# A change to a kernel

A Trainium2 kernel in raw Bass. Each change is traced through the code before it is run; then its result is given, and at the end why.

## The inputs

From the reference program:

~~~python
D_MODEL = 1024
BATCH = 1
SEQ = 512
DEPTH = 2
N_EVEN = (DEPTH + 1) // 2
N_ODD = DEPTH // 2
RMS_EPS = 1e-6
ROPE_THETA = 10000.0
Q_BLOCK = 128
GRID_W = 64
D_FF = 2816
A_HEADS = 4
A_DH = 64
A_QK = A_HEADS * 2 * A_DH
A_V = A_HEADS * 2 * A_DH
B_HEADS = 8
B_DH = 64
B_W = B_HEADS * B_DH
NA_ROWS = 8
NA_COLS = 16
C_WIDTH = 512
C_BLOCKS = 8
C_BW = C_WIDTH // C_BLOCKS
CONV_W = 4
RG_C = 8.0
D_HEADS = 8
D_NOPE = 64
D_ROPE = 32
D_VDIM = 64
D_Q_RANK = 256
D_KV_RANK = 128
EVEN_IN = 2 * A_QK + A_V + 3 * B_W
EVEN_MIX = A_V + B_W
ODD_IN = 2 * C_WIDTH + D_Q_RANK + D_KV_RANK + D_ROPE
ODD_MIX = C_WIDTH + D_HEADS * D_VDIM
kernel_name = "hybrid_diff_na_rglru_mla_encoder"
~~~

The reference program's inputs, by name, type and shape:

~~~text
x: float32 [1, 512, 1024]
ffn1_norm: float32 [2, 1024]
ffn1_wg: float32 [2, 1024, 2816]
ffn1_wu: float32 [2, 1024, 2816]
ffn1_wd: float32 [2, 2816, 1024]
mix_norm: float32 [2, 1024]
ffn2_norm: float32 [2, 1024]
ffn2_wg: float32 [2, 1024, 2816]
ffn2_wu: float32 [2, 1024, 2816]
ffn2_wd: float32 [2, 2816, 1024]
final_norm: float32 [1024]
ev_w_in: float32 [1, 1024, 3072]
ev_w_out: float32 [1, 1024, 1024]
diff_lam: float32 [1, 4, 64]
diff_subln: float32 [1, 128]
na_rpb: float32 [1, 8, 15, 31]
od_w_in: float32 [1, 1024, 1440]
od_w_out: float32 [1, 1024, 1024]
conv_w: float32 [1, 4, 512]
conv_b: float32 [1, 512]
rg_wa: float32 [1, 2, 8, 64, 64]
rg_ba: float32 [1, 2, 512]
rg_wx: float32 [1, 2, 8, 64, 64]
rg_bx: float32 [1, 2, 512]
rg_lam: float32 [1, 2, 512]
mla_gq: float32 [1, 256]
mla_gkv: float32 [1, 128]
mla_wuq: float32 [1, 256, 768]
mla_wukv: float32 [1, 128, 1024]
~~~

## The kernel

This version passes the check below. Parts that the changes do not touch are left out, as marked.

~~~python
from contextlib import ExitStack
import numpy as np
import concourse.bass as bass
from concourse import mybir
ACT = mybir.ActivationFunctionType
ALU = mybir.AluOpType
AX = mybir.AxisListType.X
F32 = mybir.dt.float32
F32R = mybir.dt.float32r
P = 128
SEQ, D, FF = 512, 1024, 2816
KD = D // P
TT = SEQ // P
NF = FF // P
PAIRS = NF // 2
UNIT = 2048
EPS = 1e-6
GRID_R, GRID_C = 8, 64
WIN = 32
WSTART = (0, 8, 24, 32)
MTYPE = (0, 1, 1, 2)
NEG = -1.0e30
FFN_UNITS = 3 * PAIRS
EVEN_UNITS = 12 + 4
ODD_UNITS = 6 + 3 + 4
U_FFN = (0, FFN_UNITS + EVEN_UNITS, 2 * FFN_UNITS + EVEN_UNITS, 3 * FFN_UNITS + EVEN_UNITS + ODD_UNITS)
# ... lines 27 to 33 stand in the diff
A11, A12, A21, A22 = range(4, 8)
B11, B21, B22 = range(4, 7)
STEPS = ((0, A11, B11), (0, A12, B21), (0, S2, S2), (0, S3, S3), (0, S1, S1), (0, S4, B22), (1, A11, B11),
         (0, A22, S4), (1, S2, S2), (1, A12, B21), (1, S1, S1), (1, S3, S3), (1, S4, B22), (1, A22, S4))
N_STEP = len(STEPS)
def build_trunk(nc, xT, units, gains, consts, colvec, lamvec, rpb, ident_d, perm_d, rope_a, rope_d, masks_d, out):
    ctx = ExitStack()
    with ctx:
        def sem(name):
            return ctx.enter_context(nc.semaphore(name))
        def sb(name, shape, dt=F32, stack=ctx):
            return stack.enter_context(nc.sbuf_tensor(name, shape, dt))
        x = sb("x", [P, KD, SEQ])
        xgh = sb("xgh", [P, KD, SEQ], F32R)
        xgl = sb("xgl", [P, KD, SEQ], F32R)
        raw = sb("raw", [P, 2, UNIT])
        wh = sb("wh", [P, 2, UNIT], F32R)
        wl = sb("wl", [P, 2, UNIT], F32R)
        rB = sb("rB", [P, SEQ])
        sqt = sb("sqt", [P, 2, SEQ])
        std = sqt[:, 0, :]
        acc = sb("acc", [P, SEQ])
        ones = sb("ones", [P, P])
        ident = sb("ident", [P, P])
        gain = sb("gain", [P, 7 * KD])
        cvec = sb("cvec", [P, 48])
        small = sb("small", [P, 88])
        ffn_mem = ExitStack()
        a32 = sb("a32", [P, NF, SEQ], F32, ffn_mem)
        tmh = sb("tmh", [P, 4, 4, HALF], F32R, ffn_mem)
        tml = sb("tml", [P, 4, 4, HALF], F32R, ffn_mem)
        tg = sb("tg", [P, 2, SEQ], F32, ffn_mem)
        sg = sb("sg", [P, 2, SEQ], F32, ffn_mem)
        mc = sb("mc", [P, 2, 3, HALF], F32, ffn_mem)
        sum_mem = ExitStack()
        ws = sb("ws", [P, 4, SEQ], F32, sum_mem)
        sum_mem.close()
        ash = sb("ash", [P, 2, SEQ], F32R, ffn_mem)
        asl = sb("asl", [P, 2, SEQ], F32R, ffn_mem)
        xn = a32[:, 14:22, :]
        tm32 = a32[:, 6:14, :].rearrange("p (t a) (b n) -> p t (a b) n", t=4, b=2)
        ffn_mem.close()
        even_mem = ExitStack()
        oA = sb("oA", [P, 4, SEQ], F32, even_mem)
        relb = sb("relb", [P, 8, 8, 48], F32, even_mem)
        mask = acc[:, 0:3 * WIN].rearrange("p (m c) -> p m c", m=3)
        diff_mem = ExitStack()
        qah = sb("qah", [P, 4, SEQ], F32R, diff_mem)
        qal = sb("qal", [P, 4, SEQ], F32R, diff_mem)
        kah = sb("kah", [P, 4, SEQ], F32R, diff_mem)
        kal = sb("kal", [P, 4, SEQ], F32R, diff_mem)
        vah = sb("vah", [P, TT, 512], F32R, diff_mem)
        val = sb("val", [P, TT, 512], F32R, diff_mem)
        eA = sb("eA", [P, 2, 2, SEQ], F32, diff_mem)
        lamb = eA[:, 0, 0, 0:256]
        lamp = eA[:, 0, 1, 0:128].rearrange("p (a e) -> p a e", a=2)
        aT_mem = ExitStack()
        aTh = sb("aTh", [P, 2, TT, 2 * P], F32R, aT_mem)
        aTl = sb("aTl", [P, 2, TT, 2 * P], F32R, aT_mem)
        aT_mem.close()
        cosA = sb("cosA", [P, SEQ], F32, diff_mem)
        sinA = sb("sinA", [P, SEQ], F32, diff_mem)
        permA = sb("permA", [P, P], F32, diff_mem)
        q32 = sb("q32", [P, 2, SEQ], F32, diff_mem)
        qc = sb("qc", [P, 2, SEQ], F32, diff_mem)
        qs = sb("qs", [P, 2, SEQ], F32, diff_mem)
        diff_mem.close()
        qbh = sb("qbh", [P, 4, SEQ], F32R, even_mem)
        qbl = sb("qbl", [P, 4, SEQ], F32R, even_mem)
        kbh = sb("kbh", [P, 4, SEQ], F32R, even_mem)
        kbl = sb("kbl", [P, 4, SEQ], F32R, even_mem)
        vbh = sb("vbh", [P, TT, 512], F32R, even_mem)
        vbl = sb("vbl", [P, TT, 512], F32R, even_mem)
        pN = sb("pN", [P, 2, 5 * P], F32, even_mem)
        qb_mem = ExitStack()
        qb32 = sb("qb32", [P, 2, SEQ], F32, qb_mem)
        qb_mem.close()
        bTh = sb("bTh", [P, 2, 3, 2 * P], F32R, even_mem)
        bTl = sb("bTl", [P, 2, 3, 2 * P], F32R, even_mem)
        bm = sb("bm", [P, 2, 8, 8, WIN], F32, even_mem)
# ... lines 114 to 171 left out
        w_hi = sem("w_hi")
# ... lines 173 to 175 left out
        w_half = sem("w_half")
# ... lines 177 to 183 left out
        rstd = sem("rstd")
# ... lines 185 to 187 left out
        xn_done = sem("xn_done")
# ... lines 189 to 192 left out
        s_prod = sem("s_prod")
# ... lines 194 to 203 left out
        def split_hi(act, c, p=0, n=UNIT):
            act.wait_ge(raw_in[c % 2], 16 * p + 16 * (c // 2 + 1))
            if c >= 2:
                act.wait_ge(w_half, 4 * p + 2 * (c - 1))
            nc.scalar.activation(wh[:, c % 2, 0:n], raw[:, c % 2, 0:n], ACT.Copy).then_inc(w_hi, 1)
        def split_lo(dve, c, p=0, n=UNIT):
            dve.wait_ge(w_hi, 2 * p + c + 1)
            nc.vector.tensor_tensor(wl[:, c % 2, 0:n], raw[:, c % 2, 0:n], wh[:, c % 2, 0:n].bitcast(F32),
                                    ALU.subtract).then_inc(w_lo, 1)
        def quarter(q):
            return slice(q * UNIT // 4, (q + 1) * UNIT // 4)
        def split_hi_part(act, c, q, nth):
            if q == 0:
                act.wait_ge(raw_in[c % 2], 16 * (c // 2 + 1))
                act.wait_ge(w_half, 2 * (c - 1))
# ... lines 219 to 243 left out
        def block_T2(pe, dsts, c, wait_x, step=256, m_step=P):
            s = c % 2
            for k in range(KD):
                if wait_x is not None:
                    pe.wait_ge(xg_lo, wait_x + k + 1)
                for m in range(2):
# ... lines 250 to 252 left out
                    if k == KD - 1:
                        mm.then_inc(w_half, 1)
                if wait_x is None and k == KD // 2 - 1:
                    mm.then_inc(xg_free, 1)
        def finish_dve(dve, n, scale, last_unit, held=KD, split=None):
            for b in range(KD):
                if b == KD // 2 and split is not None:
                    split_lo(dve, split)
                if b < KD - 1:
                    dve.wait_ge(y_done, 7 * (n - 1) + b + 1)
                else:
                    dve.wait_ge(w_half, 2 * (last_unit + 1))
# ... lines 265 to 268 left out
            for b in range(held, KD) if held < KD else (KD - 1,):
                if n < 6:
                    lo_x(dve, n, b)
        def lo_x(dve, n, b):
            dve.wait_ge(xg_hi, 8 * n + b + 1)
            nc.vector.scalar_tensor_tensor(xgl[:, b, :], x[:, b, :], gain[:, n * KD + b:n * KD + b + 1],
                                           xgh[:, b, :].bitcast(F32), ALU.mult, ALU.subtract).then_inc(xg_lo, 1)
        def finish_act(act, n, last_unit=None, held=KD, split=None):
            for b in range(KD):
                if b == KD // 2 and split is not None:
                    split_hi(act, split)
                if n:
                    act.wait_ge(x_new, 8 * (n - 1) + b + 1)
                else:
                    act.wait_ge(x_in[b // 2], 16)
                if n < 6 and b < held:
                    if b >= 6 and last_unit is not None:
                        act.wait_ge(w_half, 2 * (last_unit + 1))
                    nc.scalar.activation(xgh[:, b, :], x[:, b, :], ACT.Copy,
                                         scale=gain[:, n * KD + b:n * KD + b + 1]).then_inc(xg_hi, 1)
                if b == 0 and n:
                    act.wait_ge(ssum_done, n)
                if b == 1 and n:
                    act.wait_ge(sq_sum, 7 * n)
                if b >= 3:
                    act.wait_ge(sq_sum, 7 * n + b - 2)
                dst = acc[:, :] if b == 0 else sqt[:, b % 2, :]
                nc.scalar.activation(dst, x[:, b, :], ACT.Square).then_inc(sq_done, 1)
            for b in range(held, KD):
                act.wait_ge(w_half, 2 * (last_unit + 1))
                nc.scalar.activation(xgh[:, b, :], x[:, b, :], ACT.Copy,
                                     scale=gain[:, n * KD + b:n * KD + b + 1]).then_inc(xg_hi, 1)
        def finish_pool(pool, n):
            for b in range(1, KD):
                pool.wait_ge(sq_done, 8 * n + b + 1)
                if b >= 2:
                    pool.wait_ge(sq_sum, 7 * n + b - 1)
                nc.gpsimd.tensor_tensor(acc[:, :], acc[:, :], sqt[:, b % 2, :], ALU.add).then_inc(sq_sum, 1)
        def norm_pe(pe, n, bank):
            pe.wait_ge(sq_sum, 7 * (n + 1))
            nc.tensor.matmul(ps[:, bank, :], ones[:, :], acc[:, :], start=True, stop=True).then_inc(ssum_done, 1)
        def norm_act(act, n, bank):
            act.wait_ge(ssum_done, n + 1)
            if n:
                act.wait_ge(rstd, n)
            nc.scalar.activation(std, ps[:, bank, :], ACT.Sqrt, bias=col(C_EPS),
                                 scale=1.0 / D).then_inc(std_done, 1)
        def norm_dve(dve, n):
            dve.wait_ge(std_done, n + 1)
            nc.vector.reciprocal(rB[:, :], std).then_inc(rstd, 1)
        def ffn_up_pe(pe, f, B, n, p):
            c0, c1 = B + 2 * p, B + 2 * p + 1
            pe.wait_ge(w_lo, c0 + 1)
            if p == 0:
                block_T2(pe, (ps[:, 0, :], ps[:, 1, :]), c0, 8 * n, P, 1024)
                norm_pe(pe, n, 4)
            else:
                pe.wait_ge(tg_done, 2 * NS * f + 2 * p)
                for m in range(2):
                    block_T(pe, ps[:, m, :], c0, m, step=P, m_step=1024).then_inc(w_half, 1)
            pe.wait_ge(w_lo, c1 + 1)
            if p:
                pe.wait_ge(a32_done, 22 * f + 2 * p)
            if p < NS - 1:
                for m in range(2):
                    block_T(pe, ps[:, 2 + m, :], c1, m, step=P, m_step=1024).then_inc(w_half, 1)
            else:
                block_T2(pe, (ps[:, 2, :], ps[:, 3, :]), c1, None, P, 1024)
        def slot(buf, B, j):
            q = j % 7
            half = B % 2 if q < 4 else 1 - B % 2
            return buf[:, half, (q % 4) * 512:(q % 4 + 1) * 512]
        def operand(B, j):
            x_, a, _ = STEPS[j]
            return ws[:, a, :] if a < A11 else raw[:, (B + x_) % 2, (a - A11) * 512:(a - A11 + 1) * 512]
        def right(b, k):
            if b < B11:
                return tmh[:, b, k, :], tml[:, b, k, :]
            rows, cols = {B11: (k, slice(0, HALF)), B21: (4 + k, slice(0, HALF)), B22: (4 + k, slice(HALF, SEQ))}[b]
            return xgh[:, rows, cols], xgl[:, rows, cols]
        def left_count(f, r, j):
            return (7 + 12 * RP) * f + 7 + 12 * r + j + 1 - (j >= 7)
        def prod_wait(eng, f, B, r, j):
            if j in (9, 13):
                eng.wait_ge(w_half, 2 * (B + 2 * NS + 2 * r) + (2 if j == 9 else 4))
            else:
                eng.wait_ge(s_prod, 12 * RP * f + 12 * r + j + 1 - (j > 9))
        def prod_pe(pe, f, B, r, j):
            x_, a, b = STEPS[j]
            first = isinstance(r, int) and r == 0
            copies, combs = 6 * RP * f + 6 * r + 3 * x_, 8 * RP * f + 8 * r + 4 * x_
            if a == A22:
                pe.wait_ge(w_lo, B + 2 * NS + 2 * r + x_ + 1)
            elif first and j < 2:
                pe.wait_ge(s_lo, (7 + 12 * RP) * f + 9 + j)
            else:
                pe.wait_ge(s_lo, left_count(f, r, j))
            if a == A11 and not first:
                pe.wait_ge(s_comb, combs - 4)
            if first and j == 0:
                pe.wait_ge(tg_done, 2 * NS * (f + 1))
            if first and j == 3:
                pe.wait_ge(a32_done, 22 * f + 2 * NS)
            if a == S2:
                pe.wait_ge(s_copy, copies + 1)
            if a == S1:
                pe.wait_ge(s_copy, copies + 2)
            if a == A22:
                pe.wait_ge(s_comb, combs + 2)
            bank = 4 * x_ + {A11: 0, S2: 0, S1: 0, A12: 1, S3: 2, A22: 2, S4: 3}[a]
            lh, ll = slot(wh, B, j), slot(wl, B, j)
            for k in range(4):
                mm = three(ps[:, bank, 0:HALF], lh[:, k * P:(k + 1) * P], ll[:, k * P:(k + 1) * P], *right(b, k),
                           k == 0 and a in (A11, A12, S3, S4), k == 3, a in (S2, S1, A22))
            mm.then_inc(*((w_half, 2) if j in (9, 13) else (s_prod, 1)))
        def prods_pe(pe, f, B, r):
            for j in range(N_STEP):
                prod_pe(pe, f, B, r, j)
        def left_hi(act, f, B, r, j):
            x_, a, _ = STEPS[j]
            first = isinstance(r, int) and r == 0
            c = B + 2 * NS + x_
            if j >= 7:
                prod_wait(act, f, B, r, j - 7)
            elif not first:
                prod_wait(act, f, B, r - 1, j + 7)
            else:
                act.wait_ge(w_half, 2 * (B + 2 * NS - (1 if j < 4 else 0)))
            if a < A11:
                act.wait_ge(s_sum, (4 + 8 * RP) * f + 4 + 8 * r + 4 * x_ + a + 1)
            else:
                act.wait_ge(raw_in[c % 2], 16 * r + 16 * (c // 2 + 1))
            ins = nc.scalar.activation(slot(wh, B, j), operand(B, j), ACT.Copy)
            ins.then_inc(w_hi if a == A22 else s_hi, 1)
        def left_lo(dve, f, B, r, j):
            x_, a, _ = STEPS[j]
            first = isinstance(r, int) and r == 0
            if a == A22:
                dve.wait_ge(w_hi, B + 2 * NS + 2 * r + x_ + 1)
            else:
                dve.wait_ge(s_hi, left_count(f, r, j) - (3 if first and j < 4 else 0))
            ins = nc.vector.tensor_tensor(slot(wl, B, j), operand(B, j), slot(wh, B, j).bitcast(F32), ALU.subtract)
            ins.then_inc(w_lo if a == A22 else s_lo, 1)
        def left_sums_pool(pool, f, B, r, x_):
            first = isinstance(r, int) and r == 0
            c = B + 2 * NS + x_
            q = [raw[:, c % 2, i * 512:(i + 1) * 512] for i in range(4)]
            done = (4 + 8 * RP) * f + 4 + 8 * r + 4 * x_
            pool.wait_ge(raw_in[c % 2], 16 * r + 16 * (c // 2 + 1))
            for i, (u, v, op) in enumerate(((q[2], q[3], ALU.add), (ws[:, S1, :], q[0], ALU.subtract),
                                            (q[0], q[2], ALU.subtract), (q[1], ws[:, S2, :], ALU.subtract))):
                if x_:
                    pool.wait_ge(s_lo, left_count(f, r, (4, 2, 3, 5)[i]) - (3 if first and i in (1, 2) else 0))
                elif not first:
                    pool.wait_ge(s_lo, left_count(f, r - 1, (10, 8, 11, 12)[i]))
                if i in (1, 3):
                    pool.wait_ge(s_sum, done + i)
                nc.gpsimd.tensor_tensor(ws[:, i, :], u, v, op).then_inc(s_sum, 1)
        def copy_act(act, f, B, r, j):
            x_, a, _ = STEPS[j]
            prod_wait(act, f, B, r, j)
            nc.scalar.activation(mc[:, x_, (A11, S2, S1).index(a), :], ps[:, 4 * x_, 0:HALF],
                                 ACT.Copy).then_inc(s_copy, 1)
        def silu_act(act, f, r, m):
            act.wait_ge(s_comb, 8 * RP * f + 8 * r + 3 + m)
            act.wait_ge(a32_done, 22 * f + 2 * NS + 2 * r - 1 + m)
            nc.scalar.activation(sg[:, m, :], tg[:, m, :], ACT.Silu).then_inc(silu_done, 1)
        def comb_dve(dve, f, B, r, x_, i):
            j = ((1, 4, 5, 7), (9, 11, 12, 13))[x_][i]
            m, cols = ((0, slice(0, HALF)), (1, slice(HALF, SEQ)), (0, slice(HALF, SEQ)), (1, slice(0, HALF)))[i]
            bank, part = ((1, 0), (2, 2), (3, 2), (2, 1))[i]
            prod_wait(dve, f, B, r, j)
            dve.wait_ge(s_copy, 6 * RP * f + 6 * r + 3 * x_ + (1, 3, 3, 3)[i])
            if x_ == 0:
                if i == 0:
                    dve.wait_ge(silu_done, 22 * f + 2 * NS + 2 * r)
                dst = tg[:, m, cols]
            else:
                dst = a32[:, bass.ds(2 * NS + 2 * r + m, 1), cols]
            nc.vector.tensor_tensor(dst, ps[:, 4 * x_ + bank, 0:HALF], mc[:, x_, part, :], ALU.add).then_inc(s_comb, 1)
        def a_dve(dve, f, r, m):
            dve.wait_ge(s_comb, 8 * RP * f + 8 * r + 7 + m)
# ... lines 451 to 464 stand in the diff
                    left_hi(act, f, B, r_next, j + 6 - N_STEP)
        def prods_dve(dve, f, B, r, r_next, c_down=None):
            for j in range(N_STEP):
                i = {1: (0, 0), 4: (0, 1), 5: (0, 2), 7: (0, 3), 9: (1, 0), 11: (1, 1), 12: (1, 2), 13: (1, 3)}.get(j)
                if i is not None:
                    comb_dve(dve, f, B, r, *i)
                if j >= 12:
                    a_dve(dve, f, r, j - 12)
                if j + 5 < N_STEP:
# ... lines 474 to 480 stand in the diff
            done = (4 + 8 * RP) * f
            for i, (dst, u, v) in enumerate(((0, b[1], b[0]), (2, b[3], b[1]), (1, b[3], tm32[:, 0]), (3, b[2], tm32[:, 1]))):
                if i < 2:
                    pool.wait_ge(xn_done, 8 * f + 4 * (i + 1))
                else:
                    pool.wait_ge(s_sum, done + 2 * i - 3)
                nc.gpsimd.tensor_tensor(tm32[:, dst], u, v, ALU.subtract).then_inc(s_sum, 1)
        def right_part(i):
            rows, cols = ((slice(0, 4), slice(0, HALF)), (slice(4, 8), slice(0, HALF)), (slice(4, 8), slice(HALF, SEQ)))[i]
            return xgh[:, rows, cols], xgl[:, rows, cols], xn[:, rows, cols]
        def sums_hi(act, f, t):
            act.wait_ge(s_sum, (4 + 8 * RP) * f + (1, 3, 3, 4)[t])
            nc.scalar.activation(tmh[:, t], tm32[:, t], ACT.Copy).then_inc(s_hi, 1)
        def sums_lo(dve, f, t):
            dve.wait_ge(s_hi, (7 + 12 * RP) * f + t + 1)
            nc.vector.tensor_tensor(tml[:, t], tm32[:, t], tmh[:, t].bitcast(F32), ALU.subtract).then_inc(s_lo, 1)
        def right_hi(act, f, B, i):
            if i == 0:
                act.wait_ge(xg_free, f + 1)
            else:
                act.wait_ge(w_half, 2 * (B + 2 * NS))
            h, _, x32 = right_part(i)
            nc.scalar.activation(h, x32, ACT.Copy).then_inc(s_hi, 1)
        def right_lo(dve, f, i):
            dve.wait_ge(s_hi, (7 + 12 * RP) * f + 9 + i)
            h, l, x32 = right_part(i)
            nc.vector.tensor_tensor(l, x32, h.bitcast(F32), ALU.subtract).then_inc(s_lo, 1)
        def a_part(i, k2):
            return (ash[:, k2, :], asl[:, k2, :]) if i % 2 == 0 else (tmh[:, 0, 2 * k2:2 * k2 + 2, :], tml[:, 0, 2 * k2:2 * k2 + 2, :])
        def a_tile(i, k2, j=0):
            a = a32[:, bass.ds(2 * i + 4 * j + k2, 1), :]
            return a if i % 2 == 0 else a.rearrange("p o (a b) -> p (o a) b", a=2)
        def a_hi_act(act, f, i, j=0):
            for k2 in range(2):
                act.wait_ge(a32_done, 22 * f + 2 * i + 4 * j + k2 + 1)
                if i == 0 and k2 == 0 and isinstance(j, int):
                    act.wait_ge(s_lo, left_count(f, RP - 1, 12))
                nc.scalar.activation(a_part(i, k2)[0], a_tile(i, k2, j), ACT.Copy).then_inc(a_hi, 1)
        def a_lo_dve(dve, f, i, j=0):
            for k2 in range(2):
                dve.wait_ge(a_hi, 22 * f + 2 * i + 4 * j + k2 + 1)
                h, l = a_part(i, k2)
                nc.vector.tensor_tensor(l, a_tile(i, k2, j), h.bitcast(F32), ALU.subtract).then_inc(a_lo, 1)
        def down_pe(pe, f, c, i, j=0):
            s = c % 2
            pe.wait_ge(w_lo, 2 * j + c + 1)
            pe.wait_ge(a_lo, 22 * f + 2 * i + 4 * j + 2)
            for k2 in range(2):
                for b in range(KD):
                    if i == 0 and k2 == 0 and isinstance(j, int) and b in (0, 4):
                        pe.wait_ge(s_comb, 8 * RP * (f + 1) - (0 if b else 4))
                    o = k2 * D + b * P
                    mm = three(ps[:, b, :], wh[:, s, o:o + P], wl[:, s, o:o + P], *a_part(i, k2),
                               i == 0 and isinstance(j, int) and k2 == 0, False)
                mm.then_inc(w_half, 1)
        def down_last_pe(pe, c, src):
            s = c % 2
            pe.wait_ge(w_lo, c + 1)
            for b in range(KD):
                for k2 in range(2):
                    o = k2 * D + b * P
                    mm = three(ps[:, b, :], wh[:, s, o:o + P], wl[:, s, o:o + P], *src(k2), False, k2 == 1)
                if b < KD - 1:
                    mm.then_inc(y_done, 1)
                else:
                    mm.then_inc(w_half, 2)
        def ffn_pe(pe, f, B, n):
            for p in range(NS):
                ffn_up_pe(pe, f, B, n, p)
            prods_pe(pe, f, B, 0)
            with pe.Fori(1, RP) as r:
                prods_pe(pe, f, B, r)
            c = B + 2 * PAIRS
            down_pe(pe, f, c, 0)
            with pe.Fori(0, (PAIRS - 3) // 2) as j:
                for t in (1, 2):
                    down_pe(pe, f, c + t, t, j)
            down_pe(pe, f, c + 9, 9)
            pe.wait_ge(a_lo, 22 * (f + 1))
            down_last_pe(pe, c + 10, lambda k2: a_part(10, k2))
        def ffn_act(act, f, B, n, last):
            for p in range(NS):
                split_hi(act, B + 2 * p + 1)
                if p == 0:
                    norm_act(act, n, 4)
                for m in range(2):
                    act.wait_ge(tg_done, 2 * NS * f + 2 * p + m + 1)
# ... lines 568 to 575 stand in the diff
            right_hi(act, f, B, 1)
            right_hi(act, f, B, 2)
            left_hi(act, f, B, 0, 4)
            left_hi(act, f, B, 0, 5)
# ... lines 580 to 589 stand in the diff
                    a_hi_act(act, f, t, j)
            if not last:
# ... lines 592 to 616 stand in the diff
                for m in range(2):
                    dve.wait_ge(w_half, 2 * (B + 2 * p + 1) + m + 1)
# ... lines 619 to 624 stand in the diff
            c = B + 2 * PAIRS
            prods_dve(dve, f, B, 0, 1)
# ... lines 627 to 633 stand in the diff
                    a_lo_dve(dve, f, t, j)
            if not last:
                split_lo(dve, c + PAIRS)
            finish_dve(dve, n + 1, 0.5, c + PAIRS - 1)
# ... lines 638 to 650 stand in the diff
            finish_pool(pool, n + 1)
        q32_done = sem("q32_done")
        qc_done = sem("qc_done")
        rot_done = sem("rot_done")
        qs_done = sem("qs_done")
        qr_done = sem("qr_done")
        qa_hi = sem("qa_hi")
        qa_lo = sem("qa_lo")
        va_hi = sem("va_hi")
        va_lo = sem("va_lo")
        rcol_done = sem("rcol_done")
        rcol_read = sem("rcol_read")
        lam_done = sem("lam_done")
        lam_exp = sem("lam_exp")
        sa_done = sem("sa_done")
        mxa_done = sem("mxa_done")
        ea_done = sem("ea_done")
        reca_done = sem("reca_done")
        map2_done = sem("map2_done")
        wa_done = sem("wa_done")
        ta_done = sem("ta_done")
        ah_done = sem("ah_done")
        al_done = sem("al_done")
        pa_done = sem("pa_done")
        oa_done = sem("oa_done")
        ssa_done = sem("ssa_done")
        asum_done = sem("asum_done")
        arms_done = sem("arms_done")
        rsa_done = sem("rsa_done")
        oan_done = sem("oan_done")
        mix_hi = sem("mix_hi")
        mix_lo = sem("mix_lo")
        mask_in = sem("mask_in")
        qb32_done = sem("qb32_done")
        qb_hi = sem("qb_hi")
        qb_lo = sem("qb_lo")
        vt_done = sem("vt_done")
        vb_hi = sem("vb_hi")
        vb_lo = sem("vb_lo")
        bm_done = sem("bm_done")
        pn_zero = sem("pn_zero")
        wo_done = sem("wo_done")
        wo_read = sem("wo_read")
        odd_in = sem("odd_in")
        in_read = sem("in_read")
        pad_done = sem("pad_done")
        u_done = sem("u_done")
        u_hi = sem("u_hi")
        u_lo = sem("u_lo")
        gate_done = sem("gate_done")
        sig_done = sem("sig_done")
        th_done = sem("th_done")
        tmax_done = sem("tmax_done")
        a_done = sem("a_done")
        asq_done = sem("asq_done")
        asqo_done = sem("asqo_done")
        vv_done = sem("vv_done")
        mult_done = sem("mult_done")
        one_done = sem("one_done")
        iu_done = sem("iu_done")
        bt_done = sem("bt_done")
        h_done = sem("h_done")
        hs_done = sem("hs_done")
        gelu_done = sem("gelu_done")
        oc_done = sem("oc_done")
        omix_hi = sem("omix_hi")
        omix_lo = sem("omix_lo")
        csq_done = sem("csq_done")
        csq_sum = sem("csq_sum")
        cs_done = sem("cs_done")
        cstd_done = sem("cstd_done")
        crs_done = sem("crs_done")
        cqn_done = sem("cqn_done")
        cq_hi = sem("cq_hi")
        cq_lo = sem("cq_lo")
        qd_ps = sem("qd_ps")
        kd_ps = sem("kd_ps")
        vd_ps = sem("vd_ps")
        qd32_done = sem("qd32_done")
        qdc_done = sem("qdc_done")
# ... lines 731 to 776 left out
        def norm_reads_pe(pe):
            pe.wait_ge(rstd, 2)
            for t in range(TT):
                mm = nc.tensor.matmul(ps[:, 5, t:t + 1], rB[0:1, t * P:(t + 1) * P], ones[0:1, 0:1],
# ... lines 781 to 824 left out
        def na_block_pe(pe, i):
# ... lines 826 to 831 left out
            block_T(pe, ps[:, i % 2, :], c, i % 2).then_inc(w_half, 1)
# ... lines 833 to 860 left out
        def diff_act(act):
            for i in range(21):
# ... lines 863 to 875 left out
                if i == 18:
                    split_hi(act, BE + 7)
# ... lines 878 to 894 left out
        def diff_dve(dve):
            for i in range(20):
# ... lines 897 to 909 left out
                if i == 18:
                    split_lo(dve, BE + 7)
# ... lines 912 to 991 left out
        def wo_first_pe(pe, z):
# ... lines 993 to 1003 left out
            if k == 3:
                mm.then_inc(*((w_half, 2) if b % 4 == 3 else (wo_done, 1)))
        def wo_first_dve(dve, b):
            if b % 4 == 3:
                dve.wait_ge(w_half, 2 * (BE + 12 + b // 4 + 1))
# ... lines 1009 to 1011 left out
        def wo_second_pe(pe):
            for b in range(KD):
# ... lines 1014 to 1028 left out
                mm.then_inc(*((w_half, 2) if b % 4 == 3 else (y_done, 1)))
# ... lines 1030 to 1041 left out
        def na_act(act):
            for i in range(20):
# ... lines 1044 to 1064 left out
                if i < 4:
                    a = i
                    act.wait_ge(oan_done, a + 1)
                    act.wait_ge(w_half, 2 * (BE + 12))
# ... lines 1069 to 1267 left out
        def down_mixer_part(pe, B, j, k2, banks, split_done, gates, last):
# ... lines 1269 to 1278 left out
            if last:
                mm.then_inc(w_half, last)
# ... lines 1281 to 1300 left out
        def even_pe(pe):
# ... lines 1302 to 1305 left out
            for i in range(2, 8):
# ... lines 1307 to 1310 left out
                block_T(pe, ps[:, qa_bank(i), :], c, i % 2).then_inc(w_half, 1)
# ... lines 1312 to 1315 left out
            for v in range(2):
                c = BE + 4 + v
                pe.wait_ge(w_lo, c + 1)
                for t in range(TT):
# ... lines 1320 to 1326 left out
                    if t % 2:
                        mm.then_inc(w_half, 1)
# ... lines 1329 to 1360 left out
        def even_act(act):
            even_load(act)
            for i in range(8):
                c = BE + i // 2
                if i % 2 == 0:
                    split_hi(act, c + 1)
# ... lines 1367 to 1374 left out
            split_hi(act, BE + 5)
            qa_hi_act(act, 7)
            for v in range(2):
                c = BE + 4 + v
                if v:
                    split_hi(act, c + 1)
                for t in range(TT):
                    act.wait_ge(w_half, 2 * c + t // 2 + 1)
# ... lines 1383 to 1390 left out
            for i in range(12):
                c = BE + 6 + i // 2
                if i and i % 2 == 0:
                    split_hi(act, c + 1)
# ... lines 1395 to 1412 left out
            split_hi(act, BE + 15)
# ... lines 1414 to 1418 left out
        def even_dve(dve):
# ... lines 1420 to 1425 left out
            for i in range(8):
                c = BE + i // 2
                if i % 2 == 0:
                    split_lo(dve, c + 1)
                if i == 0:
                    norm_dve(dve, 1)
                    dve.wait_ge(rstd, 2)
                dve.wait_ge(w_half, 2 * c + i % 2 + 1)
                if i >= 2:
                    dve.wait_ge(qc_done, i - 1)
                nc.vector.tensor_tensor(q32[:, i % 2, :], ps[:, qa_bank(i), :], rB[:, :], ALU.mult).then_inc(q32_done, 1)
# ... lines 1437 to 1446 left out
            split_lo(dve, BE + 5)
            qa_dve(dve, 7)
            for v in range(2):
                c = BE + 4 + v
                if v:
                    split_lo(dve, c + 1)
# ... lines 1453 to 1466 left out
            for i in range(12):
                c = BE + 6 + i // 2
                if i and i % 2 == 0:
                    split_lo(dve, c + 1)
# ... lines 1471 to 1473 left out
                dve.wait_ge(w_half, 2 * c + i % 2 + 1)
# ... lines 1475 to 1478 left out
                if i < 4 or i >= 8:
                    nc.vector.scalar_tensor_tensor(qb32[:, i % 2, :].rearrange("p (c r) -> p r c", r=GRID_R),
                                                   ps[:, i % 2, :].rearrange("p (r c) -> p r c", r=GRID_R),
                                                   QS if i < 4 else 1.0,
                                                   rB[:, :].rearrange("p (r c) -> p r c", r=GRID_R),
                                                   ALU.mult, ALU.mult).then_inc(qb32_done, 1)
                else:
                    nc.vector.tensor_tensor(qb32[:, i % 2, :], ps[:, i % 2, :], rB[:, :],
# ... lines 1487 to 1498 left out
            split_lo(dve, BE + 15)
# ... lines 1500 to 1534 left out
        def odd_block_pe(pe, i):
# ... lines 1536 to 1541 left out
            block_T(pe, ps[0:rows, i % 4, :], c, m, width=rows).then_inc(w_half, 1)
        def odd_pe(pe):
# ... lines 1544 to 1556 left out
            for g in range(8):
# ... lines 1558 to 1562 left out
                for kind in range(2):
# ... lines 1564 to 1568 left out
                    else:
                        mm.then_inc(w_half, 2)
# ... lines 1571 to 1585 left out
            for h in range(8):
# ... lines 1587 to 1592 left out
                mm.then_inc(*((qd_ps, 1) if h < 7 else (w_half, 2)))
                if h >= 2:
                    pe.wait_ge(kd_lo, h - 1)
                three(ps[:, 4 + h % 2, :], wh[:, sk, h * P:(h + 1) * P], wl[:, sk, h * P:(h + 1) * P],
                      cqh[:, 2, :], cql[:, 2, :], True, True).then_inc(*((kd_ps, 1) if h < 7 else (w_half, 2)))
# ... lines 1598 to 1609 left out
        def odd_act(act):
# ... lines 1611 to 1613 left out
            split_hi(act, BO + 1)
            norm_act(act, 4, 4)
            split_hi(act, BO + 2)
            split_hi(act, BO + 3)
            u_hi_act(0)
            split_hi(act, U_GATE)
# ... lines 1620 to 1623 left out
            act.wait_ge(rstd, 5)
# ... lines 1625 to 1628 left out
            split_hi(act, U_GATE + 1)
# ... lines 1630 to 1634 left out
            for g in range(8):
                c, d = g // 2, g % 2
                for kind in range(2):
                    act.wait_ge(gate_done, 2 * g + kind + 1) if (g, kind) != (7, 1) else                         act.wait_ge(w_half, 2 * (U_GATE + 1))
# ... lines 1639 to 1641 left out
            split_hi(act, U_GATE + 2)
# ... lines 1643 to 1653 left out
            split_hi(act, U_UQ, n=1536)
# ... lines 1655 to 1657 left out
            split_hi(act, U_UKV, n=1024)
# ... lines 1659 to 1663 left out
            for i in range(10):
# ... lines 1665 to 1667 left out
                elif i < 9:
                    act.wait_ge(qd_ps, i) if i < 8 else act.wait_ge(w_half, 2 * (U_UQ + 1))
# ... lines 1670 to 1675 left out
                if 0 <= h < 8:
                    act.wait_ge(kd_ps, h + 1) if h < 7 else act.wait_ge(w_half, 2 * (U_UKV + 1))
# ... lines 1678 to 1694 left out
            for j in range(2, 5):
                split_hi(act, U_WO + j)
# ... lines 1697 to 1703 left out
        def odd_dve(dve):
            def evac(i):
# ... lines 1706 to 1708 left out
                dve.wait_ge(w_half, 2 * c + m + 1)
                nc.vector.tensor_tensor(dst, ps[0:rows, i % 4, :], rB[0:rows, :], ALU.mult).then_inc(in_read, 1)
# ... lines 1711 to 1714 left out
            split_lo(dve, BO + 1)
            nc.vector.memset(xcp[:, :, 0:1], 0.0).then_inc(pad_done, 1)
            nc.vector.memset(xcp[:, :, SEQ + 1:SEQ + 3], 0.0).then_inc(pad_done, 1)
            norm_dve(dve, 4)
            dve.wait_ge(rstd, 5)
            evac(0)
            evac(1)
            split_lo(dve, BO + 2)
            evac(2)
            evac(3)
            for i in range(4, 8):
                if i % 2 == 0:
                    split_lo(dve, BO + i // 2 + 1)
# ... lines 1728 to 1731 left out
            split_lo(dve, U_GATE + 1)
# ... lines 1733 to 1747 left out
            split_lo(dve, U_GATE + 2)
# ... lines 1749 to 1771 left out
            for c in range(4):
# ... lines 1773 to 1777 left out
                if c == 0:
                    evac(11)
                    split_lo(dve, U_UQ, n=1536)
# ... lines 1781 to 1787 left out
            split_lo(dve, U_UKV, n=1024)
# ... lines 1789 to 1823 left out
            for j in range(2, 5):
                split_lo(dve, U_WO + j)
# ... lines 1826 to 1917 left out
        def _(act):
            act.dma_start(gain[:, :], gains).then_inc(gain_in, 16)
# ... lines 1920 to 1926 left out
            split_hi(act, 0)
# ... lines 1928 to 1938 left out
        def _(dve):
            dve.wait_ge(gain_in, 16)
            split_lo(dve, 0)
# ... lines 1942 to 1951 left out
            norm_dve(dve, 6)
            dve.wait_ge(rstd, 7)
            for b in range(KD):
                dve.wait_ge(sq_done, 8 * 7)
                nc.vector.scalar_tensor_tensor(x[:, b, :], x[:, b, :], gain[:, 6 * KD + b:6 * KD + b + 1],
                                               rB[:, :], ALU.mult, ALU.mult).then_inc(out_done, 1)
# ... lines 1958 to 2046 left out
~~~

## The check

Each version is built for the chip and then run in the instruction-level simulator with its race detector on. The run must end, and the outputs must be finite and agree with the reference within bounds. A version can fail by a data race, a semaphore race, a deadlock, NaN or inf, wrong values, a read of memory that it has not written, or a refusal by the build. The simulator fills memory that was never written with NaN and refuses most reads of bytes that still belong to an earlier tile. The race detector takes semaphore waits and drains, with what follows from them, as order. Queue order serves between TensorE's matmuls and transposes, except in the row-tile case below; on another engine it does not order a compute instruction's write after an earlier compute instruction's read, whatever the distance. It also counts as data races, when nothing orders them, two engines on one PSUM bank and 32-partition quadrant, reads included; two matmuls from different row tiles of one tiling mode into one bank and quadrant; and two Pool instructions in which different Q7 cores both read or both write the same 16 partitions, the cores being counted from each operand's start partition. A wait on an engine's compute instruction covers its earlier compute instructions. Most reads of SBUF or PSUM bytes last written under another tensor's name are refused, padding included.

## Change 1, to the kernel above

~~~diff
--- before.py
+++ after.py
@@ -27,7 +27,7 @@
 U_EVEN = FFN_UNITS
 U_ODD = U_FFN[2] + FFN_UNITS
 N_UNITS = 4 * FFN_UNITS + EVEN_UNITS + ODD_UNITS
-NS = 2
+NS = 3
 RP = PAIRS - NS
 HALF = SEQ // 2
 S1, S2, S3, S4 = range(4)
@@ -451,14 +451,18 @@
             dve.wait_ge(silu_done, 22 * f + 2 * NS + 2 * r + m + 1)
             a = a32[:, bass.ds(2 * NS + 2 * r + m, 1), :]
             nc.vector.tensor_tensor(a, a, sg[:, m, :], ALU.mult).then_inc(a32_done, 1)
-        def prods_act(act, f, B, r, r_next):
+        def prods_act(act, f, B, r, r_next, c_down=None):
             for j in range(N_STEP):
+                if j == 9 and r_next is None:
+                    split_hi(act, c_down)
                 if j in (0, 2, 4, 6, 8, 10):
                     copy_act(act, f, B, r, j)
                 if j == 5:
                     silu_act(act, f, r, 0)
                 if j == 8:
                     silu_act(act, f, r, 1)
+                    if r_next is None:
+                        a_hi_act(act, f, 0)
                 if j + 6 < N_STEP:
                     left_hi(act, f, B, r, j + 6)
                 elif r_next is not None:
@@ -474,7 +478,8 @@
                     left_lo(dve, f, B, r, j + 5)
                 elif r_next is not None:
                     left_lo(dve, f, B, r_next, j + 5 - N_STEP)
-                if j == 11 and r_next is None:
+                if j == 9 and r_next is None:
+                    a_lo_dve(dve, f, 0)
                     split_lo(dve, c_down)
         def right_pool(pool, f):
             b = [xn[:, 4 * (i // 2):4 * (i // 2) + 4, HALF * (i % 2):HALF * (i % 2 + 1)] for i in range(4)]
@@ -568,8 +573,9 @@
                     nc.scalar.activation(sg[:, m, :], tg[:, m, :], ACT.Silu).then_inc(silu_done, 1)
                 if p < NS - 1:
                     split_hi(act, B + 2 * p + 2)
-            for t in range(4):
-                sums_hi(act, f, t)
+                if p == 1:
+                    for t in range(4):
+                        sums_hi(act, f, t)
             for j in range(4):
                 left_hi(act, f, B, 0, j)
             right_hi(act, f, B, 0)
@@ -580,10 +586,8 @@
             prods_act(act, f, B, 0, 1)
             with act.Fori(1, RP - 1) as r:
                 prods_act(act, f, B, r, r + 1)
-            prods_act(act, f, B, RP - 1, None)
             c = B + 2 * PAIRS
-            split_hi(act, c)
-            a_hi_act(act, f, 0)
+            prods_act(act, f, B, RP - 1, None, c)
             with act.Fori(0, (PAIRS - 1) // 2) as j:
                 for t in (1, 2):
                     split_hi(act, c + t, j)
@@ -592,25 +596,27 @@
                 split_hi(act, c + PAIRS)
             finish_act(act, n + 1)
         def ffn_dve(dve, f, B, n, last):
+            def normed(k):
+                nc.vector.scalar_tensor_tensor(xn[:, k, :], x[:, k, :], gain[:, n * KD + k:n * KD + k + 1],
+                                               rB[:, :], ALU.mult, ALU.mult).then_inc(xn_done, 1)
+            split_lo(dve, B + 1)
+            norm_dve(dve, n)
+            dve.wait_ge(rstd, n + 1)
             for p in range(NS):
-                split_lo(dve, B + 2 * p + 1)
-                if p == 0:
-                    norm_dve(dve, n)
-                    dve.wait_ge(rstd, n + 1)
                 for m in range(2):
                     dve.wait_ge(w_half, 2 * (B + 2 * p) + m + 1)
                     if p:
                         dve.wait_ge(a32_done, 22 * f + 2 * p - 1 + m)
                     nc.vector.tensor_tensor(tg[:, m, :], ps[:, m, :], rB[:, :], ALU.mult).then_inc(tg_done, 1)
-                if p == 0:
-                    for k in range(KD):
-                        nc.vector.scalar_tensor_tensor(xn[:, k, :], x[:, k, :], gain[:, n * KD + k:n * KD + k + 1],
-                                                       rB[:, :], ALU.mult, ALU.mult).then_inc(xn_done, 1)
                 if p < NS - 1:
                     split_lo(dve, B + 2 * p + 2)
-                else:
+                if p == 0:
+                    for k in range(4):
+                        normed(k)
+                if p == 1:
                     for t in range(4):
                         sums_lo(dve, f, t)
+                if p == NS - 1:
                     for j in range(4):
                         left_lo(dve, f, B, 0, j)
                     right_lo(dve, f, 0)
@@ -619,6 +625,11 @@
                     dve.wait_ge(s2_done, 2 * NS * f + 2 * p + m + 1)
                     nc.vector.tensor_tensor(a32[:, 2 * p + m, :], ps[:, 2 + m, :], sg[:, m, :],
                                             ALU.mult).then_inc(a32_done, 1)
+                if p < NS - 1:
+                    split_lo(dve, B + 2 * p + 3)
+                if p == 0:
+                    for k in range(4, KD):
+                        normed(k)
             right_lo(dve, f, 1)
             right_lo(dve, f, 2)
             left_lo(dve, f, B, 0, 4)
@@ -627,7 +638,6 @@
             with dve.Fori(1, RP - 1) as r:
                 prods_dve(dve, f, B, r, r + 1)
             prods_dve(dve, f, B, RP - 1, None, c)
-            a_lo_dve(dve, f, 0)
             with dve.Fori(0, (PAIRS - 1) // 2) as j:
                 for t in (1, 2):
                     split_lo(dve, c + t, j)
@@ -638,13 +648,14 @@
         def ffn_pool(pool, f, B, n):
             pool.wait_ge(rstd, n + 1)
             for p in range(NS):
+                if p == NS - 1:
+                    left_sums_pool(pool, f, B, 0, 0)
                 for m in range(2):
                     pool.wait_ge(silu_done, 22 * f + 2 * p + m + 1)
                     nc.gpsimd.tensor_tensor(sg[:, m, :], sg[:, m, :], rB[:, :], ALU.mult).then_inc(s2_done, 1)
                 if p == 0:
                     right_pool(pool, f)
-            for x_ in range(2):
-                left_sums_pool(pool, f, B, 0, x_)
+            left_sums_pool(pool, f, B, 0, 1)
             with pool.Fori(1, RP) as r:
                 for x_ in range(2):
                     left_sums_pool(pool, f, B, r, x_)
~~~

### Trace

1. The hunks in order.
- `NS` 2 to 3, so `RP` is 8. This touches every count with NS or RP, the a32 tiles, and the up units B..B+5.
- `prods_act` gains `split_hi(act, c_down)` at j==9 (writes wh) and `a_hi_act(act, f, 0)` at j==8 (writes ash).
- `prods_dve`: the tail moves from j==11 to j==9 and gains `a_lo_dve` (writes asl); `split_lo` writes wl.
- `ffn_act`: `sums_hi` moves into p==1, and the separate split and a_hi after the last product round go.
- `ffn_dve`: `xn` is made in two halves, `split_lo(B+2p+3)` moves to the end of a pair, `sums_lo` moves to p==1, and the trailing `a_lo_dve` goes.
- `ffn_pool`: the x_=0 left sums move before the s2 products of p=2.

2. Counts for NS=3, with f=0, B=0. The ups use units 0..5. Products of r use units 6+2r and 7+2r, and r=7 uses 20 and 21. The down projection starts at c=22. a32_done counts 6 from the ups and 16 from the products, 22 in all. The s_hi order is sums 1..4, left 0..3 at 5..8, right 0 at 9, right 1 and 2 at 10 and 11, left 4 at 12. `left_count(0,0,4)` = 7+0+4+1 = 12, and left 0 waits for 8-3 = 5. Both agree.

3. Do the extra up tiles hit aliases? `a32[:, 2 * p + m, :]` for p=2 writes tiles 4 and 5. `tm32` is 6:14 and `xn` is 14:22, so both are clear. The products begin at tile 6, which is tm32[0]. That comb on DVE waits for a product, which waits for s_lo past the sums' splits. Those splits waited for s_hi, and sums_hi for s_sum up to 4, so Pool's reads of tm32 are finished too. Ordered.

4. Can the reshuffled ups hang?
- DVE runs split 1, norm, tg 0 and 1, split 2, xn 0..3, a32 0 and 1, split 3, xn 4..7. Act runs split 1, norm, silus, split 2, then split 3 once w_half reaches 4, meaning unit 1 is done.
- PE's unit 1 needs only w_lo 2. Pool's `right_pool` waits for xn_done 4 and 8, after having issued s2 for p=0, so a32 of p=0 is not blocked.
- In p=1, DVE runs tg, split 4, sums_lo; Act runs split 3, silus, split 4, sums_hi, and Pool has everything for s_sum 4. Then come a32 2 and 3 and split 5.
- In p=2, Act runs split 5 and silus. DVE runs tg 4 and 5, then left_lo 0..3, which need left_hi 0..3. Left_hi 2 needs s_sum from `left_sums_pool(pool, f, B, 0, 0)`, now issued before s2 of p=2. It needs only raw unit 6. The DMA line that frees that raw slot is left out; on the natural reading it depends on unit 4's split, already past. No cycle shows in the printed lines.

5. Do sg and tg stay ordered at p=1 and 2? The silu write into sg[m] waits for tg_done 2p+m+1. That tg write waited for `a32_done, 22 * f + 2 * p - 1 + m`, the last reader of sg[m]. It holds for p=2 as well (3+m).

6. `left_sums_pool` x_=0 writes ws, whose bytes are ash and asl. Among the FFNs' own instructions, the last readers of those are the previous FFN's down matmuls. Pool waits for rstd n+1 first, which follows `finish_dve` and with it the last down unit's w_half. The x_=1 sums keep their s_lo waits on left 4, 2, 3, 5.

7. Is `a_hi_act` at j==8 of r=7 early over ws? The ws operands are steps 2, 3, 4, 5, 8, 10, 11 and 12. Act has issued left_hi up to 13 by j=7. `act.wait_ge(s_lo, left_count(f, RP - 1, 12))` needs DVE's left_lo 12, issued at DVE's j=7, and this had waited for Act's own left_hi 12. All ws reads are done, Pool's included, since they precede s_sum for S4. DVE's asl write waits for a_hi and inherits that. DVE's j=7 needs copies 0, 2, 4 and product 7, none behind Act's j=8. No hang.

8. Now `split_hi(act, c_down)` at j==9, with c=22, B=0. It waits for raw_in[0], then `w_half, 2 * (c - 1)` = 42. Who reaches 42? Units 0..19 give 40. In r=7, `mm.then_inc(*((w_half, 2) if j in (9, 13) ...` gives 42 when product 9 completes and 44 at product 13. The split may therefore start once product 9 is done.

9. It writes `wh[:, c % 2, 0:n]` = wh[:, 0, 0:2048], the whole half. Which products still read that half? `q = j % 7`, `half = B % 2 if q < 4 else 1 - B % 2`. Steps 7, 8, 9, 10 give q = 0, 1, 2, 3, all in half 0. Steps 11, 12, 13 lie in half 1. Step 10, (1, S1, S1), thus reads wh[:, 0, 1536:2048], and it comes after product 9.

10. Does some other wait on Act cover product 10? Before j==9, Act has run copy 8 (`prod_wait` for product 8), `silu_act` 1 (s_comb from combs 0..3 of x_=0 and an earlier a32_done), and a_hi (a32_done 1 and 2, s_lo for left 12). The s_lo wait says the left operands were written by DVE, not that PE consumed them. Copy 10, which waits for product 10, stands after the split: the new `if j == 9` comes in iteration 9, copy 10 in iteration 10. In the previous version the split followed all of `prods_act`, hence copy 10. That protecting wait is now behind the write.

11. Does PE order it from its side? Product 10 waits for s_lo of left 10 and for `s_copy, copies + 2`, which is copy 8. Copy 8 precedes the split on Act, so product 10 may start before the split but nothing makes it finish first. The Act write of wh columns 1536..2047 and the PE read of them are unordered.

12. The DVE twin. At j=9, `comb_dve` for (1,0) waits for product 9 through w_half and for copy 6. Then a_lo, then `split_lo(dve, c_down)`, which waits for w_hi from the early split and writes wl[:, 0, 0:2048]. Product 10 reads wl slot 3. At the old j==11 place, comb (1,1) had waited for s_prod of product 11, which covers product 10. At j==9 nothing does, so a second unordered pair exists on wl.

13. Is another failure met sooner in FFN 0? Banks 0 and 1 are guarded by tg_done 6 and banks 2 and 3 by `a32_done, 22 * f + 2 * NS`. `right_hi` 0 waits for xg_free, given by unit 5 at k=3. Slots 0..3 wait for w_half 10 and slots 4..6 for 12. These hold.

14. Weighing. The early splits of unit 22 overwrite slot 3 of wh and wl without any wait on product 10, in every FFN. Timing may well leave the values right, but the detector counts only waits and drains, with what follows from them. The forecast is a data race between Act's (then DVE's) split and PE's step 10 matmuls, in the last product round of the first FFN.

Verdict before the run: it fails with a data race (chance of passing: 4 in 100).

### Result

The version failed with a data race.

~~~text
RaceCondition: Single-core race (core 0)
WRITE(wh) without proper synchronization with prior op READ(wh) which is PE instruction #1587, but this WRITE is only synchronized with PE instructions through #1585.
Prior Instruction I-1765 :  PE Matmult out=[dt.float32@ps_set+2048:[[4096, 128], [1, 256]]] in=[dt.float32r@tml_set:[[4096, 128], [1, 256]], dt.float32r@wh_set+1536:[[4096, 128], [1, 128]]] start_tensor_calc=False stop_tensor_calc=False tile_size=(128, 128) tile_position=(0, 0) 
Current Instruction I-8569 : ACT Activation wait:S[w_half]>=42 out=[dt.float32r@wh_set:[[4096, 128], [1, 2048]]] in=[dt.float32@raw_set:[[4096, 128], [1, 2048]], 0, 1, 0] func=ActivationFunctionType.Copy  update:S[w_hi]++1
~~~

## Trying a fix

Steps 8 to 11 found this: Act's write of wh, released at `w_half` >= 42, meets PE's read #1587 from wh+1536, slot 3, step 10, while only #1585 is covered. The split needs product 10's wait, which copy 10 supplies. Step 12's wl twin then inherits it through `w_hi`.

~~~diff
--- before.py
+++ after.py
@@ -454,8 +454,8 @@
         def prods_act(act, f, B, r, r_next, c_down=None):
             for j in range(N_STEP):
-                if j == 9 and r_next is None:
-                    split_hi(act, c_down)
                 if j in (0, 2, 4, 6, 8, 10):
                     copy_act(act, f, B, r, j)
+                if j == 10 and r_next is None:
+                    split_hi(act, c_down)
                 if j == 5:
                     silu_act(act, f, r, 0)
~~~

Copy 10 waits for product 10, the last reader of the half that unit c overwrites, so the wh write is ordered; DVE's wl write waits for `w_hi`. DVE now stalls at j=9 until copy 10, but product 10 needs only left 10 and copy 8, both issued earlier, so no cycle closes. No count changes. The remaining risk is a fault in the down projection or a later layer that the first one hid. Chance of passing: 88 in 100.

The patched version passed the check.

The run confirms that the split placed behind copy 10 closes the fault and brings neither another race nor a deadlock in the simulator; the patched version was not run on a chip. The patch cures the fault. It gives up the overlap of both unit-22 splits with product 10, and DVE now waits at j==9 for the later `w_hi`. In the last round Act has nothing to issue in `prods_act` after copy 10, so its split again directly follows copy 10, as before change 1: the patch takes back the early split on Act, while `a_hi_act` at j==8 and the DVE tail at j==9 stay. No other printed place needs mending, and the hunks were not tested singly.

## Why change 1 failed

The rule that decides the case is that a semaphore wait covers PE's work only up to the instruction that raises the count to the awaited value. It comes from the code, the check's text and the message.

Before the change the split followed all of `prods_act`, copy 10's wait included. On DVE, product 11's wait in `comb_dve` came first.

The Trainium skill's overview calls unsynchronised access to the same memory by independent engines a real hazard, so a chip is exposed as well. Whether values would go wrong there is not run.

The trace in hindsight. The forecast was right, by the real cause; steps 8 to 11 decided it and hold. Recounted and correct: RP=8, the s_hi order, copy 8 as the wait of product 10, and the tg_done 6 guard. The result confirms the `wh` pair. The `wl` pair of step 12 is not named by the message; it follows from the same count, and the patched version does not have it, since its `w_hi` wait now inherits product 10. Step 4 rested on the left-out raw DMA line, by "the natural reading". The patched version keeps the same reshuffled ups, `a_hi_act` at j==8, and `a_lo_dve` and `split_lo` at j==9, which settles the doubts of steps 4 to 7 for the simulator only.

To carry over. When a buffer refill is moved earlier past waits on the same engine, find the exact instruction that raises its remaining semaphore to the awaited value, and check that every reader of every slot in the refilled half comes no later than that instruction or is covered by another wait that still stands before the refill, as copy 10's wait does in the patched version.
